# A change to a kernel

A Trainium2 kernel in Tile for eight cores. Each change is traced through the code before it is run; then its result is given, and at the end why.

## The inputs

From the reference program:

~~~python
D_MODEL = 2048
BATCH = 1
SEQ = 256
DEPTH = 1
MIX_WIDTH = D_MODEL
HEAD_DIM = 128
ATTN_WIDTH = MIX_WIDTH // 2
ATTN_HEADS = ATTN_WIDTH // HEAD_DIM
POOL_WIDTH = MIX_WIDTH - ATTN_WIDTH
POOL_WINDOWS = (2, 4, 8, 16)
POOL_GROUPS = len(POOL_WINDOWS)
POOL_GROUP_WIDTH = POOL_WIDTH // POOL_GROUPS
IN_WIDTH = 3 * ATTN_WIDTH + POOL_WIDTH
MOBA_BLOCK = 256
MOBA_TOPK = 3
Q_CHUNK = 64
REL_BUCKETS = 32
REL_MAX_DIST = 1024
D_FF = 256 * ((8 * D_MODEL // 3 + 255) // 256)
CONV_WIDTH = 3
EPS = 1e-6
NEG = -1e30
kernel_name = 'hybrid_moba_pool_convffn'
_drawn_inputs = setup_float32
def setup_float32(seed: int = 0) -> dict:
    key = jax.random.key(0)
    ks = jax.random.split(key, 16)
    f32 = jnp.float32
    nrm = lambda k, shape, s: jax.random.normal(k, shape, f32) * s
    return {
        'x': nrm(ks[0], (BATCH, SEQ, D_MODEL), 1.0),
        'attn_norm_g': 1.0 + nrm(ks[1], (DEPTH, D_MODEL), 0.02),
        'w_in': nrm(ks[2], (DEPTH, D_MODEL, IN_WIDTH), D_MODEL ** -0.5),
        'q_norm_g': 1.0 + nrm(ks[3], (DEPTH, HEAD_DIM), 0.02),
        'k_norm_g': 1.0 + nrm(ks[4], (DEPTH, HEAD_DIM), 0.02),
        'rel_bias': nrm(ks[5], (ATTN_HEADS, REL_BUCKETS), 0.5),
        'pool_w': nrm(ks[6], (DEPTH, POOL_GROUPS, POOL_GROUP_WIDTH, POOL_GROUP_WIDTH), POOL_GROUP_WIDTH ** -0.5),
        'pool_scale': 1.0 + nrm(ks[7], (DEPTH, POOL_WIDTH), 0.1),
        'w_out': nrm(ks[8], (DEPTH, MIX_WIDTH, D_MODEL), MIX_WIDTH ** -0.5),
        'ffn_norm_g': 1.0 + nrm(ks[9], (DEPTH, D_MODEL), 0.02),
        'w_up': nrm(ks[10], (DEPTH, D_MODEL, 2 * D_FF), D_MODEL ** -0.5),
        'conv_w': nrm(ks[11], (DEPTH, CONV_WIDTH, 2 * D_FF), CONV_WIDTH ** -0.5),
        'conv_b': nrm(ks[12], (DEPTH, 2 * D_FF), 0.01),
        'w_down': nrm(ks[13], (DEPTH, D_FF, D_MODEL), D_FF ** -0.5),
    }
def setup_float32(seed=0):
    import zlib
    import numpy as np
    out = dict(_drawn_inputs(seed))
    spreads = {}
    factors = {'attn_norm_g': 4.403, 'q_norm_g': 8.0, 'k_norm_g': 8.0, 'ffn_norm_g': 4.177, 'conv_b': 8.0}
    for name, (base, spread) in spreads.items():
        noise = np.random.default_rng([zlib.crc32(name.encode()), seed]).standard_normal(out[name].shape)
        drawn = base * np.exp(spread * noise) if base else spread * noise
        out[name] = __import__('jax').numpy.asarray(drawn.astype(out[name].dtype))
    for name, factor in factors.items():
        out[name] = (out[name] * factor).astype(out[name].dtype)
    return out
def setup_inputs():
    return {k: jnp.asarray(v).astype(jnp.bfloat16) for k, v in setup_float32(0).items()}
~~~

## The kernel

This version passes the check below.

~~~python
import numpy as np
import ml_dtypes
from concourse import mybir, bass
from concourse.masks import make_identity
ACT = mybir.ActivationFunctionType
ALU = mybir.AluOpType
AX = mybir.AxisListType
BF = mybir.dt.bfloat16
F32 = mybir.dt.float32
F16 = mybir.dt.float16
EPS = 1e-6
D = 2048
FF = 5632
FC = 704
NEG = -1e30
BUCKET_STARTS = list(range(17)) + [21, 27, 35, 46, 59, 77, 99, 128, 166, 216]
def input_shard_spec():
    return {}
def bucket_table():
    tab = np.zeros((33, 384), np.float32)
    for m in range(384):
        dist = 255 - m
        if dist < 0:
            tab[32, m] = 1.0
        else:
            tab[sum(1 for s in BUCKET_STARTS if s <= dist) - 1, m] = 1.0
    return tab.astype(ml_dtypes.bfloat16)
def pool_table():
    tab = np.zeros((4, 256, 256), np.float32)
    for g, w in enumerate((2, 4, 8, 16)):
        for t in range(256):
            lo = max(t + 1 - w, 0)
            tab[g, lo:t + 1, t] = 1.0 / (t + 1 - lo)
            tab[g, t, t] -= 1.0
    return tab.reshape(4 * 256, 256).astype(ml_dtypes.bfloat16)
def kernel(tc, ins, outs):
    nc = tc.nc
    out = outs[0]
    x, w_in, w_out, w_up, w_down = ins["x"], ins["w_in"], ins["w_out"], ins["w_up"], ins["w_down"]
    onehot_d = nc.inline_tensor(bucket_table(), name="bucket_onehot")
    pool_d = nc.inline_tensor(pool_table(), name="pool_mix")
    pid = nc.sync.partition_id()
    grp = pid // 2
    from contextlib import ExitStack
    with ExitStack() as es:
        sb = es.enter_context(tc.sbuf_pool(name="sbuf", bufs=1))
        wk = es.enter_context(tc.sbuf_pool(name="work", bufs=2))
        pp = es.enter_context(tc.psum_pool(name="ps", bufs=1))
        dp = es.enter_context(tc.tile_pool(name="dram", bufs=1, space=bass.MemoryType.DRAM))
        es.enter_context(tc.manual_schedule(engines={
            mybir.EngineType.PE, mybir.EngineType.Activation, mybir.EngineType.DVE,
            mybir.EngineType.Pool, mybir.EngineType.SP}))
        g_pool = sb.tile([128, 8, 256], BF, name="g_pool")
        g_attn = sb.tile([128, 8, 256], BF, name="g_attn")
        g_h = [sb.tile([128, 8, 256], BF, name=f"g_h{m}") for m in range(2)]
        g_ss = sb.tile([128, 256], BF, name="g_ss")
        g_act = [sb.tile([128, 8, 256], BF, name=f"g_act{i}") for i in range(5)]
        g_acth = sb.tile([64, 8, 256], BF, name="g_acth")
        g_out = [sb.tile([128, 8, 256], BF, name=f"g_out{t}") for t in range(2)]
        shared = [g_pool, g_attn, *g_h, g_ss, *g_act, g_acth, *g_out]
        cc = es.enter_context(tc.collective(
            replica_groups=[list(range(8))], shared_outs=[t[:] for t in shared], sems=len(shared)))
        sems = iter(cc.sems)
        def gather(dst, src, pattern="R p f -> S p R f"):
            s = next(sems)
            inc = cc.remote_dma_broadcast_einops(dst[:], src[:], remote_sem=s, repeat=pattern)
            cc.wait_inc(s, inc, acquire=[dst[:]])
        def after(dma, ins):
            tc.add_manual_dep(dma.ins, ins.ins.name, mybir.DependencyInfo(
                mybir.DependencyClass.Sync, mybir.DependencyReason.DATA), reason="load order")
        V, A, T, sp, gp = nc.vector, nc.scalar, nc.tensor, nc.sync, nc.gpsimd
        zero = sb.tile([128, 512], BF, name="zero")
        V.memset(zero[:], 0.0)
        def keep_warm(n, bank):
            pw_ = pp.tile([128, 512], F32, name="pwarm", tag=bank)
            for _ in range(n):
                T.matmul(pw_[:], zero[:, 0:128], zero[:], start=True, stop=True)
        keep_warm(10, "b0")
        grow = sb.tile([16, 128], BF, name="grow")
        gp.dma_start(out=grow[:], in_=ins["attn_norm_g"][0].rearrange("(k p) -> k p", p=128))
        ident = sb.tile([128, 128], BF, name="ident")
        make_identity(nc, ident[:])
        onehot = sb.tile([33, 384], BF, name="onehot")
        gp.dma_start(out=onehot[:], in_=onehot_d[:, :])
        gpid = gp.partition_id()
        ggrp = gpid // 2
        idh = sb.tile([128, 128], F16, name="idh")
        V.tensor_copy(idh[:], ident[:])
        relc = sb.tile([33, 1], BF, name="relc")
        V.memset(relc[:], NEG)
        eps = sb.tile([128, 1], F32, name="eps")
        V.memset(eps[:], EPS)
        warm = sb.tile([128, 1], F32, name="warm")
        A.activation(warm[:], eps[:], ACT.Sqrt)
        ones = sb.tile([128, 128], BF, name="ones")
        V.memset(ones[:], 1.0)
        rows = sb.tile([5, 128], BF, name="rows")
        gp.dma_start(out=rows[0:1, :], in_=ins["q_norm_g"][:, :])
        gp.dma_start(out=rows[1:2, :], in_=ins["k_norm_g"][:, :])
        rv = sb.tile([128, 3], BF, name="rv")
        pb = pp.tile([128, 3], F32, name="pb", tag="b7")
        psg = pp.tile([128, 16], BF, name="psg", tag="b2")
        T.transpose(psg[:], grow[:], ident[0:16, 0:16])
        xs = [sb.tile([128, D], BF, name=f"x{t}") for t in range(2)]
        for t in range(2):
            for c in range(0, D, 1024):
                sp.dma_start(out=xs[t][:, c:c + 1024], in_=x[0, t * 128:(t + 1) * 128, c:c + 1024])
        sp.dma_start(out=relc[0:32, :], in_=ins["rel_bias"][bass.ds(pid, 1), :].rearrange("a (p f) -> (a p) f", f=1))
        xT = sb.tile([128, 16, 256], F16, name="xT")
        ssx = sb.tile([128, 2, 3], F32, name="ssx")
        rms = sb.tile([128, 2], F32, name="rms")
        rinv = sb.tile([128, 2], F32, name="rinv")
        rbf = sb.tile([128, 2], BF, name="rbf")
        fix = sb.tile([128, 2], F32, name="fix")
        rx = sb.tile([128, 2], F32, name="rx")
        epsx = sb.tile([128, 2], F32, name="epsx")
        diag = [sb.tile([128, 128], BF, name=f"diag{t}") for t in range(2)]
        junk = sb.tile([128, 1024], BF, name="junk")
        junk2 = sb.tile([128, 512], BF, name="junk2")
        gT = sb.tile([128, 16], F32, name="gT")
        col = sb.tile([128, 52], F32, name="col")
        def squares(t):
            A.activation(junk[:], xs[t][:, 0:1024], ACT.Square, accum_out=ssx[:, t, 0:1])
            V.scalar_tensor_tensor(junk2[:], xs[t][:, 1024:1536], 1.0, xs[t][:, 1024:1536],
                                   op0=ALU.mult, op1=ALU.mult, accum_out=ssx[:, t, 1:2])
            A.activation(junk[:, 0:512], xs[t][:, 1536:D], ACT.Square, accum_out=ssx[:, t, 2:3])
        def make_diag(t):
            V.tensor_reduce(rms[:, t:t + 1], ssx[:, t, :], axis=AX.X, op=ALU.add)
            A.activation(rms[:, t:t + 1], rms[:, t:t + 1], ACT.Sqrt, bias=eps[:], scale=1.0 / D)
            V.reciprocal(rinv[:, t:t + 1], rms[:, t:t + 1])
            V.tensor_scalar(diag[t][:], ident[:], rinv[:, t:t + 1], None, op0=ALU.mult)
        pts = {}
        PT_BANK = (3, 4, 5, 6, 2, 7, 3, 5)
        def xpose(t, js):
            for j in js:
                pt = pts[t, j] = pp.tile([128, 4, 128], F32, name="pt", tag=f"b{PT_BANK[4 * t + j]}")
                for k in range(4):
                    T.matmul(pt[:, k, :], xs[t][:, (4 * j + k) * 128:(4 * j + k + 1) * 128], diag[t][:],
                             start=k == 0, stop=k == 3)
        def xevac(t, j, eng):
            pt, k0 = pts[t, j], 4 * j
            if eng == "V":
                V.tensor_tensor(xT[:, k0:k0 + 4, t * 128:(t + 1) * 128], pt[:],
                                gT[:, k0:k0 + 4].unsqueeze(2).to_broadcast([128, 4, 128]), op=ALU.mult)
            else:
                for k in range(4):
                    A.activation(xT[:, k0 + k, t * 128:(t + 1) * 128], pt[:, k, :], ACT.Identity,
                                 scale=gT[:, k0 + k:k0 + k + 1])
        pqk = [pp.tile([128, 256], F32, name=f"pqk{t}", tag=f"b{t}") for t in range(2)]
        def proj(t, ks):
            for k in ks:
                T.matmul(pqk[t][:], xT[:, k, t * 128:(t + 1) * 128], wA[:, k, 0:256], start=k == 0, stop=k == 15)
        for c in range(3):
            T.matmul(pb[:, c:c + 1], onehot[:, c * 128:(c + 1) * 128], relc[:], start=c == 0, stop=c == 2)
        squares(0)
        make_diag(0)
        V.tensor_copy(gT[:], psg[:])
        rv_done = V.tensor_copy(rv[:], pb[:])
        strip = dp.tile([1, 384], BF, name="strip")
        strip_done = gp.dma_start(out=strip[0].rearrange("(c p) -> p c", p=128), in_=rv[:])
        gp.dma_start(out=rows[2:3, :], in_=ins["pool_scale"][:, bass.ds(gpid * 128, 128)])
        gp.dma_start(out=rows[3:5, :], in_=ins["ffn_norm_g"][0:1, bass.ds(gpid * 256, 256)].rearrange("a (j c) -> (a j) c", c=128))
        flip = sb.tile([128, 128], BF, name="flip")
        gp.memset(flip[:], 0.0)
        gp.affine_select(out=flip[:], in_=flip[:], compare_op=ALU.not_equal, fill=1.0, base=-127,
                         pattern=[[1, 128]], channel_multiplier=1)
        bias = sb.tile([128, 256], BF, name="bias")
        strip_r = strip[:, :].rearrange("a f -> (a f)")
        gp.dma_start(out=bias[:], in_=bass.AP(strip_r.tensor, strip_r.offset, [[1, 128], [1, 256]]))
        pm = sb.tile([128, 2, 256], BF, name="pm")
        gp.dma_start(out=pm[:], in_=pool_d[bass.ds(ggrp * 256, 256), :].rearrange("(k p) t -> p k t", p=128))
        pw = sb.tile([128, 2, 128], BF, name="pw")
        gp.dma_start(out=pw[:], in_=ins["pool_w"][0].rearrange("g (k p) d -> p (g k) d", p=128)[:, bass.ds(ggrp * 2, 2), bass.ds(gpid % 2 * 128, 128)])
        crow = sb.tile([4, 2, FC], BF, name="crow")
        gp.dma_start(out=crow[0:3, :, :], in_=ins["conv_w"][0].rearrange("i (h f) -> i h f", h=2)[:, :, bass.ds(gpid * FC, FC)])
        gp.dma_start(out=crow[3:4, :, :], in_=ins["conv_b"].rearrange("i (h f) -> i h f", h=2)[:, :, bass.ds(gpid * FC, FC)])
        blk = sb.tile([128, 16], BF, name="blk")
        gp.memset(blk[:], 1.0)
        gp.affine_select(out=blk[:], in_=blk[:], compare_op=ALU.is_ge, fill=0.0, base=0,
                         pattern=[[-8, 16]], channel_multiplier=1)
        gp.affine_select(out=blk[:], in_=blk[:], compare_op=ALU.is_ge, fill=0.0, base=7,
                         pattern=[[8, 16]], channel_multiplier=-1)
        ub = [sb.tile([128, 2, 258], BF, name=f"ub{i}") for i in range(2)]
        for i in range(2):
            gp.memset(ub[i][:, :, 0:2], 0.0)
        wA = sb.tile([128, 16, 640], BF, name="wA")
        wiv = w_in[0].rearrange("(k p) c -> p k c", p=128)
        held = {}
        for k, n in ((0, 4), (4, 4), (8, 4), (12, 2), (14, 2)):
            for s in range(2):
                held[s, k] = sp.dma_start(out=wA[:, k:k + n, s * 128:(s + 1) * 128],
                                          in_=wiv[:, k:k + n, bass.ds(s * 1024 + pid * 128, 128)])
        for k in range(0, 16, 4):
            held[3, k] = sp.dma_start(out=wA[:, k:k + 4, 384:640], in_=wiv[:, k:k + 4, bass.ds(3072 + grp * 256, 256)])
        for k in range(0, 16, 4):
            sp.dma_start(out=wA[:, k:k + 4, 256:384], in_=wiv[:, k:k + 4, bass.ds(2048 + pid * 128, 128)])
        after(held[0, 8], rv_done)
        after(held[3, 4], strip_done)
        xmy = sb.tile([128, 2, 256], BF, name="xmy")
        sp.dma_start(out=xmy[:], in_=x[0].rearrange("(t p) c -> p t c", p=128)[:, :, bass.ds(pid * 256, 256)])
        wO = sb.tile([128, 16, 256], BF, name="wO")
        wov = w_out[0].rearrange("(k p) c -> p k c", p=128)
        for k in (8, 12, 0, 4):
            sp.dma_start(out=wO[:, k:k + 4, :], in_=wov[:, k:k + 4, bass.ds(pid * 256, 256)])
        wU = sb.tile([128, 2, 8, 2 * FC], BF, name="wU")
        wuv = w_up[0].rearrange("(R m p) c -> p m R c", m=2, p=128)
        wUh = sb.tile([128, 2, 8, 128], BF, name="wUh")
        def load_up(c0, cn, m):
            return [sp.dma_start(out=wU[:, m, r:r + 4, h_ * FC + c0:h_ * FC + c0 + cn],
                                 in_=wuv[:, m, r:r + 4, bass.ds(base + pid * FC + c0, cn)])
                    for h_, base in enumerate((0, FF)) for r in range(0, 8, 4)]
        upA0 = load_up(384, 320, 0)
        upA1 = load_up(384, 320, 1)
        upB0 = load_up(0, 384, 0)
        upB1 = load_up(0, 384, 1)
        wD = sb.tile([128, 5, 8, 256], BF, name="wD")
        wDh = sb.tile([64, 8, 256], BF, name="wDh")
        wdv = w_down[0].rearrange("(R q) c -> q R c", q=FC)
        for i in (3, 4, 5, 0, 1, 2):
            if i == 5:
                sp.dma_start(out=wDh[:], in_=wdv[640:704, :, bass.ds(pid * 256, 256)])
                continue
            for r in range(0, 8, 4):
                sp.dma_start(out=wD[:, i, r:r + 4, :], in_=wdv[i * 128:(i + 1) * 128, r:r + 4, bass.ds(pid * 256, 256)])
        xpose(0, range(4))
        squares(1)
        xevac(0, 0, "V")
        make_diag(1)
        xevac(0, 1, "A")
        xevac(0, 2, "V")
        xevac(0, 3, "A")
        proj(0, range(0, 4))
        xpose(1, range(4))
        xevac(1, 0, "V")
        xevac(1, 1, "V")
        xevac(1, 3, "A")
        xevac(1, 2, "V")
        V.tensor_copy(rbf[:], rinv[:])
        V.tensor_tensor(fix[:], rbf[:], rms[:], op=ALU.mult)
        V.reciprocal(rx[:], fix[:])
        V.tensor_tensor(fix[:], fix[:], fix[:], op=ALU.mult)
        V.tensor_scalar(epsx[:], fix[:], EPS, None, op0=ALU.mult)
        proj(0, range(4, 12))
        proj(1, range(0, 12))
        prow = pp.tile([128, 8], BF, name="prow", tag="b3")
        T.transpose(prow[:, 0:5], rows[:], ident[0:5, 0:5])
        V.tensor_copy(col[:, 0:5], prow[:, 0:5])
        V.tensor_scalar(col[:, 0:1], col[:, 0:1], 128.0 ** -0.5, None, op0=ALU.mult)
        for k in (12, 14):
            for t in range(2):
                proj(t, range(k, k + 2))
        def cwc(h_, j, i):
            c = 8 + 4 * (h_ * 5 + j) + i if j < 5 else 48 + i
            return col[:, c:c + 1]
        def cbc(h_, j):
            return cwc(h_, j, 3)
        ppp = [pp.tile([128, 256], F32, name=f"ppp{t}", tag=("b2", "b7")[t]) for t in range(2)]
        def pool_proj(t, ks):
            for k in ks:
                T.matmul(ppp[t][:], xT[:, k, t * 128:(t + 1) * 128], wA[:, k, 384:640], start=k == 0, stop=k == 15)
        qk = sb.tile([128, 2, 2, 128], F16, name="qk")
        vs = sb.tile([128, 2, 128], BF, name="vs")
        ssq = sb.tile([128, 2, 2], F32, name="ssq")
        rqk = sb.tile([128, 2, 2], F32, name="rqk")
        qkT = sb.tile([128, 2, 256], F16, name="qkT")
        pqt = [pp.tile([128, 2, 128], F16, name=f"pqt{t}", tag=("b3", "b6")[t]) for t in range(2)]
        pS = [pp.tile([128, 128 * (t + 1)], F32, name=f"pS{t}", tag=f"b{4 + t}") for t in range(2)]
        P = [sb.tile([128, 128 * (t + 1)], BF, name=f"P{t}") for t in range(2)]
        mx = sb.tile([128, 2], F32, name="mx")
        sm = sb.tile([128, 2], F32, name="sm")
        pPT = [pp.tile([128, 1 + t, 128], BF, name=f"pPT{t}", tag=f"b{t}") for t in range(2)]
        PT = [sb.tile([128, 1 + t, 128], BF, name=f"PT{t}") for t in range(2)]
        paT = [pp.tile([128, 128], F32, name=f"paT{t}", tag=f"b{3 + t}") for t in range(2)]
        aT = sb.tile([128, 256], BF, name="aT")
        ps_ = [sb.tile([128, 256], BF, name=f"p{t}") for t in range(2)]
        pv = pp.tile([128, 2, 128], F32, name="pv", tag="b6")
        pmx = [pp.tile([128, 256], F32, name=f"pmx{c}", tag=("b2", "b7")[c]) for c in range(2)]
        mxT = sb.tile([128, 2, 256], BF, name="mxT")
        pmt = pp.tile([128, 256], F32, name="pmt", tag="b5")
        mT = sb.tile([128, 256], BF, name="mT")
        def v_proj(ks):
            for t in range(2):
                for k in ks:
                    T.matmul(pv[:, t, :], xT[:, k, t * 128:(t + 1) * 128], wA[:, k, 256:384],
                             start=k == 0 and t == 0, stop=k == 15 and t == 1)
        def bias_add(t):
            w = 128 * (t + 1)
            T.matmul(pS[t][:], flip[:], bias[:, 256 - w:256], start=True, stop=False)
        def qk_xpose(t):
            for j in range(2):
                T.transpose(pqt[t][:, j, :], qk[:, t, j, :], idh[:])
            V.tensor_tensor(qkT[:, :, t * 128:(t + 1) * 128], pqt[t][:],
                            col[:, 0:2].unsqueeze(2).to_broadcast([128, 2, 128]), op=ALU.mult)
        def score(t):
            w = 128 * (t + 1)
            T.matmul(pS[t][:], qkT[:, 0, t * 128:(t + 1) * 128], qkT[:, 1, 0:w], start=False, stop=True)
            V.tensor_reduce(mx[:, t:t + 1], pS[t][:], axis=AX.X, op=ALU.max, negate=True)
            A.activation(P[t][:], pS[t][:], ACT.Exp, bias=mx[:, t:t + 1], accum_out=sm[:, t:t + 1])
        def p_xpose(t):
            V.reciprocal(sm[:, t:t + 1], sm[:, t:t + 1])
            V.tensor_scalar(P[t][:], P[t][:], sm[:, t:t + 1], None, op0=ALU.mult)
            for j in range(t + 1):
                T.transpose(pPT[t][:, j, :], P[t][:, j * 128:(j + 1) * 128], ident[:])
            A.copy(PT[t][:], pPT[t][:])
        for t in range(2):
            for j in range(2):
                A.activation(junk[:, 0:128], pqk[t][:, j * 128:(j + 1) * 128], ACT.Square, accum_out=ssq[:, t, j:j + 1])
            A.activation(rqk[:, t, :], ssq[:, t, :], ACT.Sqrt, bias=epsx[:, t:t + 1], scale=1.0 / 128)
            V.reciprocal(rqk[:, t, :], rqk[:, t, :])
            V.tensor_tensor(qk[:, t, :, :], pqk[t][:].rearrange("p (j d) -> p j d", j=2),
                            rqk[:, t, :].unsqueeze(2).to_broadcast([128, 2, 128]), op=ALU.mult)
        A.activation(warm[:], eps[:], ACT.Exp)
        pool_proj(0, range(0, 4))
        pool_proj(1, range(0, 4))
        qk_xpose(0)
        pool_proj(0, range(4, 8))
        qk_xpose(1)
        bias_add(0)
        bias_add(1)
        pool_proj(1, range(4, 8))
        score(0)
        pool_proj(0, range(8, 12))
        score(1)
        pool_proj(1, range(8, 12))
        p_xpose(0)
        pool_proj(0, range(12, 16))
        p_xpose(1)
        pool_proj(1, range(12, 16))
        A.activation(ps_[0][:], ppp[0][:], ACT.Identity, scale=rx[:, 0:1])
        V.tensor_scalar(ps_[1][:], ppp[1][:], rx[:, 1:2], None, op0=ALU.mult)
        v_proj(range(0, 4))
        v_proj(range(4, 8))
        for c in range(2):
            T.matmul(pmx[c][:], ps_[0][:, c * 128:(c + 1) * 128], pm[:, 0, :], start=True, stop=False)
            T.matmul(pmx[c][:, 128:256], ps_[1][:, c * 128:(c + 1) * 128], pm[:, 1, 128:256], start=False, stop=True)
        A.copy(mxT[:, 0, :], pmx[0][:])
        V.tensor_copy(mxT[:, 1, :], pmx[1][:])
        v_proj(range(8, 12))
        for c in range(2):
            T.matmul(pmt[:], pw[:, c, :], mxT[:, c, :], start=c == 0, stop=c == 1)
        mT_done = V.tensor_scalar(mT[:], pmt[:], col[:, 2:3], None, op0=ALU.mult)
        gather(g_pool, mT)
        v_proj(range(12, 16))
        keep_warm(2, "b0")
        A.activation(vs[:, 0, :], pv[:, 0, :], ACT.Identity, scale=rx[:, 0:1])
        V.tensor_scalar(vs[:, 1, :], pv[:, 1, :], rx[:, 1:2], None, op0=ALU.mult)
        for t in range(2):
            for j in range(t + 1):
                T.matmul(paT[t][:], vs[:, j, :], PT[t][:, j, :], start=j == 0, stop=j == t)
        A.copy(aT[:, 0:128], paT[0][:])
        aT_done = V.tensor_copy(aT[:, 128:256], paT[1][:])
        gather(g_attn, aT)
        A.activation(warm[:], eps[:], ACT.Sqrt)
        after(upA0[2], aT_done)
        pcr = pp.tile([128, 64], BF, name="pcr", tag="b0")
        for h_ in range(2):
            for j in range(5):
                c = 8 + 4 * (h_ * 5 + j)
                T.transpose(pcr[:, c:c + 4], crow[:, h_, j * 128:(j + 1) * 128], ident[0:4, 0:4])
            T.transpose(pcr[h_ * 64:h_ * 64 + 64, 48:52], crow[:, h_, 640:704], ident[0:4, 0:4])
        V.tensor_copy(col[:, 8:52], pcr[:, 8:52])
        keep_warm(2, "b1")
        px = [pp.tile([128, 256], F32, name=f"px{m}", tag=f"b{6 + m}") for m in range(2)]
        hs = [sb.tile([128, 256], BF, name=f"hs{m}") for m in range(2)]
        x1b = [sb.tile([128, 256], BF, name=f"x1b{m}") for m in range(2)]
        sq = [sb.tile([128, 256], BF, name=f"sq{m}") for m in range(2)]
        for m in range(2):
            for t in range(2):
                T.matmul(px[m][:, t * 128:(t + 1) * 128], xmy[:, t, m * 128:(m + 1) * 128], ident[:], start=t == 0, stop=False)
        for m in range(2):
            for r in range(8):
                T.matmul(px[m][:], wO[:, 8 + r, m * 128:(m + 1) * 128], g_pool[:, r, :], start=False, stop=False)
            if m == 0:
                keep_warm(2, "b1")
            for r in range(8):
                T.matmul(px[m][:], wO[:, r, m * 128:(m + 1) * 128], g_attn[:, r, :], start=False, stop=r == 7)
            hs_done = V.tensor_scalar(hs[m][:], px[m][:], col[:, 3 + m:4 + m], None, op0=ALU.mult)
            gather(g_h[m], hs[m])
            A.activation(sq[m][:], px[m][:], ACT.Square)
        pss = pp.tile([16, 256], F32, name="pss", tag="b6")
        for m in range(2):
            A.copy(x1b[m][:], px[m][:])
        for m in range(2):
            T.matmul(pss[:], blk[:], sq[m][:], start=m == 0, stop=m == 1)
        ssp = sb.tile([16, 256], BF, name="ssp")
        V.tensor_copy(ssp[:], pss[:])
        gather(g_ss, ssp, "R p f -> S (R p) f")
        after(upA1[0], hs_done)
        def half_cols(m):
            for h_ in range(2):
                V.tensor_copy(wUh[:, m, :, h_ * 64:h_ * 64 + 64], wU[:, m, :, h_ * FC + 640:h_ * FC + 704])
        pu = [pp.tile([128, 2, 256], F32, name=f"pu{i}", tag=f"b{i}") for i in range(6)]
        def up(i, m, hs_=(0, 1)):
            for h_ in hs_ if i < 5 else (0,):
                for r in range(8):
                    wt = wU[:, m, r, h_ * FC + i * 128:h_ * FC + (i + 1) * 128] if i < 5 else wUh[:, m, r, :]
                    T.matmul(pu[i][:, h_, :], wt, g_h[m][:, r, :], start=m == 0 and r == 0 and h_ == 0,
                             stop=m == 1 and r == 7 and (h_ == 1 or i == 5))
        r2 = sb.tile([128, 256], F32, name="r2")
        act = [sb.tile([128, 256], BF, name=f"act{i}") for i in range(5)] + [sb.tile([64, 256], BF, name="acth")]
        def finish(q, i):
            nh = 2 if i < 5 else 1
            u = ub[q % 2]
            V.tensor_tensor(u[:, 0:nh, 2:258], pu[i][:, 0:nh, :], r2[:].unsqueeze(1).to_broadcast([128, nh, 256]), op=ALU.mult)
            y = wk.tile([128, 2, 256], BF, name="y", tag="y")
            z = wk.tile([128, 2, 256], BF, name="z", tag="z")
            for h_ in range(nh):
                A.activation(y[:, h_, :], u[:, h_, 2:258], ACT.Identity, bias=cbc(h_, i), scale=cwc(h_, i, 2))
                A.activation(z[:, h_, :], u[:, h_, 1:257], ACT.Identity, scale=cwc(h_, i, 1))
                V.scalar_tensor_tensor(y[:, h_, :], u[:, h_, 0:256], cwc(h_, i, 0), y[:, h_, :], op0=ALU.mult, op1=ALU.add)
                V.tensor_tensor(y[:, h_, :], y[:, h_, :], z[:, h_, :], op=ALU.add)
            sg = wk.tile([128, 256], BF, name="sg", tag="sg")
            if i < 5:
                A.activation(sg[:], y[:, 0, :], ACT.Silu)
                V.tensor_tensor(act[i][:], sg[:], y[:, 1, :], op=ALU.mult)
                gather(g_act[i], act[i])
            else:
                yv = wk.tile([64, 256], BF, name="yv", tag="yv")
                A.copy(yv[:], y[64:128, 0, :])
                A.activation(sg[0:64, :], y[0:64, 0, :], ACT.Silu)
                V.tensor_tensor(act[5][:], sg[0:64, :], yv[:], op=ALU.mult)
                gather(g_acth, act[5])
        half_cols(0)
        up(3, 0, (0,))
        up(4, 0, (0,))
        up(3, 0, (1,))
        up(4, 0, (1,))
        up(5, 0)
        pssb = pp.tile([128, 256], F32, name="pssb", tag="b7")
        T.matmul(pssb[:], ones[:], g_ss[:], start=True, stop=True)
        A.activation(r2[:], pssb[:], ACT.Sqrt, bias=eps[:], scale=1.0 / D)
        V.reciprocal(r2[:], r2[:])
        A.activation(warm[:], eps[:], ACT.Silu)
        half_cols(1)
        up(3, 1)
        finish(0, 3)
        up(4, 1)
        finish(1, 4)
        up(5, 1)
        finish(2, 5)
        up(0, 0)
        up(1, 0)
        up(0, 1)
        finish(3, 0)
        up(2, 0)
        up(1, 1)
        finish(4, 1)
        up(2, 1)
        finish(5, 2)
        po = [pp.tile([128, 256], F32, name=f"po{t}", tag=f"b{6 + t}") for t in range(2)]
        ob = [sb.tile([128, 256], BF, name=f"ob{t}") for t in range(2)]
        def down(t, tiles):
            ts_ = slice(t * 128, (t + 1) * 128)
            for i in tiles:
                for r in range(8):
                    lhs, rhs = (g_act[i][:, r, ts_], wD[:, i, r, :]) if i < 5 else (g_acth[:, r, ts_], wDh[:, r, :])
                    T.matmul(po[t][:], lhs, rhs, start=False, stop=i == 2 and r == 7)
        for t in range(2):
            for m in range(2):
                T.matmul(po[t][:, m * 128:(m + 1) * 128], x1b[m][:, t * 128:(t + 1) * 128], ident[:], start=m == 0, stop=False)
        down(0, (3, 4))
        down(1, (3, 4))
        down(0, (5,))
        down(1, (5,))
        down(0, (0, 1, 2))
        down(1, (0, 1, 2))
        for t in range(2):
            ob_done = V.tensor_copy(ob[t][:], po[t][:])
            gather(g_out[t], ob[t])
        for t in range(2):
            st = sp.dma_start(out=out[0, t * 128:(t + 1) * 128, :], in_=g_out[t][:].rearrange("p r c -> p (r c)"))
            if t == 0:
                after(st, ob_done)
~~~

## The check

Each version is built for the chip and then run in the instruction-level simulator with its race detector on. The run must end, and the outputs must be finite and agree with the reference within bounds. A version can fail by a data race, a semaphore race, a deadlock, NaN or inf, wrong values, a read of memory that it has not written, or a refusal by the build. The simulator fills memory that was never written with NaN and refuses most reads of bytes that still belong to an earlier tile. Tile gives a tile its slot at its first write; tiles of one tag take their slots in the order in which the code first writes them, while other ready work may be reordered; a deadlock over slots is found when the kernel is built.

## Change 1, to the kernel above

~~~diff
--- before.py
+++ after.py
@@ -152,6 +152,10 @@
                 T.matmul(pqk[t][:], xT[:, k, t * 128:(t + 1) * 128], wA[:, k, 0:256], start=k == 0, stop=k == 15)
         for c in range(3):
             T.matmul(pb[:, c:c + 1], onehot[:, c * 128:(c + 1) * 128], relc[:], start=c == 0, stop=c == 2)
+        ppp = [pp.tile([128, 256], F32, name=f"ppp{t}", tag=("b2", "b7")[t]) for t in range(2)]
+        def pool_proj(t, ks):
+            for k in ks:
+                T.matmul(ppp[t][:], xT[:, k, t * 128:(t + 1) * 128], wA[:, k, 384:640], start=k == 0, stop=k == 15)
         squares(0)
         make_diag(0)
         V.tensor_copy(gT[:], psg[:])
@@ -186,16 +190,16 @@
         wA = sb.tile([128, 16, 640], BF, name="wA")
         wiv = w_in[0].rearrange("(k p) c -> p k c", p=128)
         held = {}
+        for k in range(0, 16, 4):
+            held[3, k] = sp.dma_start(out=wA[:, k:k + 4, 384:640], in_=wiv[:, k:k + 4, bass.ds(3072 + grp * 256, 256)])
         for k, n in ((0, 4), (4, 4), (8, 4), (12, 2), (14, 2)):
             for s in range(2):
                 held[s, k] = sp.dma_start(out=wA[:, k:k + n, s * 128:(s + 1) * 128],
                                           in_=wiv[:, k:k + n, bass.ds(s * 1024 + pid * 128, 128)])
         for k in range(0, 16, 4):
-            held[3, k] = sp.dma_start(out=wA[:, k:k + 4, 384:640], in_=wiv[:, k:k + 4, bass.ds(3072 + grp * 256, 256)])
-        for k in range(0, 16, 4):
             sp.dma_start(out=wA[:, k:k + 4, 256:384], in_=wiv[:, k:k + 4, bass.ds(2048 + pid * 128, 128)])
-        after(held[0, 8], rv_done)
-        after(held[3, 4], strip_done)
+        after(held[3, 12], rv_done)
+        after(held[0, 4], strip_done)
         xmy = sb.tile([128, 2, 256], BF, name="xmy")
         sp.dma_start(out=xmy[:], in_=x[0].rearrange("(t p) c -> p t c", p=128)[:, :, bass.ds(pid * 256, 256)])
         wO = sb.tile([128, 16, 256], BF, name="wO")
@@ -229,7 +233,7 @@
         xevac(0, 1, "A")
         xevac(0, 2, "V")
         xevac(0, 3, "A")
-        proj(0, range(0, 4))
+        pool_proj(0, range(0, 4))
         xpose(1, range(4))
         xevac(1, 0, "V")
         xevac(1, 1, "V")
@@ -240,24 +244,39 @@
         V.reciprocal(rx[:], fix[:])
         V.tensor_tensor(fix[:], fix[:], fix[:], op=ALU.mult)
         V.tensor_scalar(epsx[:], fix[:], EPS, None, op0=ALU.mult)
-        proj(0, range(4, 12))
-        proj(1, range(0, 12))
+        ps_ = [sb.tile([128, 256], BF, name=f"p{t}") for t in range(2)]
+        pmx = [pp.tile([128, 256], F32, name=f"pmx{c}", tag=("b4", "b6")[c]) for c in range(2)]
+        mxT = sb.tile([128, 2, 256], BF, name="mxT")
+        pmt = pp.tile([128, 256], F32, name="pmt", tag="b5")
+        mT = sb.tile([128, 256], BF, name="mT")
+        pool_proj(0, range(4, 16))
+        A.activation(ps_[0][:], ppp[0][:], ACT.Identity, scale=rx[:, 0:1])
+        pool_proj(1, range(0, 16))
+        A.activation(ps_[1][:], ppp[1][:], ACT.Identity, scale=rx[:, 1:2])
         prow = pp.tile([128, 8], BF, name="prow", tag="b3")
         T.transpose(prow[:, 0:5], rows[:], ident[0:5, 0:5])
         V.tensor_copy(col[:, 0:5], prow[:, 0:5])
         V.tensor_scalar(col[:, 0:1], col[:, 0:1], 128.0 ** -0.5, None, op0=ALU.mult)
-        for k in (12, 14):
-            for t in range(2):
-                proj(t, range(k, k + 2))
+        proj(0, range(0, 4))
+        proj(1, range(0, 4))
+        for c in range(2):
+            T.matmul(pmx[c][:], ps_[0][:, c * 128:(c + 1) * 128], pm[:, 0, :], start=True, stop=False)
+            T.matmul(pmx[c][:, 128:256], ps_[1][:, c * 128:(c + 1) * 128], pm[:, 1, 128:256], start=False, stop=True)
+        A.copy(mxT[:, 0, :], pmx[0][:])
+        V.tensor_copy(mxT[:, 1, :], pmx[1][:])
+        proj(0, range(4, 8))
+        proj(1, range(4, 8))
+        for c in range(2):
+            T.matmul(pmt[:], pw[:, c, :], mxT[:, c, :], start=c == 0, stop=c == 1)
+        V.tensor_scalar(mT[:], pmt[:], col[:, 2:3], None, op0=ALU.mult)
+        gather(g_pool, mT)
+        for t in range(2):
+            proj(t, range(8, 16))
         def cwc(h_, j, i):
             c = 8 + 4 * (h_ * 5 + j) + i if j < 5 else 48 + i
             return col[:, c:c + 1]
         def cbc(h_, j):
             return cwc(h_, j, 3)
-        ppp = [pp.tile([128, 256], F32, name=f"ppp{t}", tag=("b2", "b7")[t]) for t in range(2)]
-        def pool_proj(t, ks):
-            for k in ks:
-                T.matmul(ppp[t][:], xT[:, k, t * 128:(t + 1) * 128], wA[:, k, 384:640], start=k == 0, stop=k == 15)
         qk = sb.tile([128, 2, 2, 128], F16, name="qk")
         vs = sb.tile([128, 2, 128], BF, name="vs")
         ssq = sb.tile([128, 2, 2], F32, name="ssq")
@@ -272,17 +291,10 @@
         PT = [sb.tile([128, 1 + t, 128], BF, name=f"PT{t}") for t in range(2)]
         paT = [pp.tile([128, 128], F32, name=f"paT{t}", tag=f"b{3 + t}") for t in range(2)]
         aT = sb.tile([128, 256], BF, name="aT")
-        ps_ = [sb.tile([128, 256], BF, name=f"p{t}") for t in range(2)]
-        pv = pp.tile([128, 2, 128], F32, name="pv", tag="b6")
-        pmx = [pp.tile([128, 256], F32, name=f"pmx{c}", tag=("b2", "b7")[c]) for c in range(2)]
-        mxT = sb.tile([128, 2, 256], BF, name="mxT")
-        pmt = pp.tile([128, 256], F32, name="pmt", tag="b5")
-        mT = sb.tile([128, 256], BF, name="mT")
-        def v_proj(ks):
-            for t in range(2):
-                for k in ks:
-                    T.matmul(pv[:, t, :], xT[:, k, t * 128:(t + 1) * 128], wA[:, k, 256:384],
-                             start=k == 0 and t == 0, stop=k == 15 and t == 1)
+        pv = [pp.tile([128, 128], F32, name=f"pv{t}", tag=("b2", "b7")[t]) for t in range(2)]
+        def v_proj(t, ks):
+            for k in ks:
+                T.matmul(pv[t][:], xT[:, k, t * 128:(t + 1) * 128], wA[:, k, 256:384], start=k == 0, stop=k == 15)
         def bias_add(t):
             w = 128 * (t + 1)
             T.matmul(pS[t][:], flip[:], bias[:, 256 - w:256], start=True, stop=False)
@@ -310,40 +322,21 @@
             V.tensor_tensor(qk[:, t, :, :], pqk[t][:].rearrange("p (j d) -> p j d", j=2),
                             rqk[:, t, :].unsqueeze(2).to_broadcast([128, 2, 128]), op=ALU.mult)
         A.activation(warm[:], eps[:], ACT.Exp)
-        pool_proj(0, range(0, 4))
-        pool_proj(1, range(0, 4))
-        qk_xpose(0)
-        pool_proj(0, range(4, 8))
-        qk_xpose(1)
         bias_add(0)
         bias_add(1)
-        pool_proj(1, range(4, 8))
+        v_proj(0, range(0, 12))
+        qk_xpose(0)
+        v_proj(0, range(12, 16))
+        qk_xpose(1)
         score(0)
-        pool_proj(0, range(8, 12))
         score(1)
-        pool_proj(1, range(8, 12))
+        A.activation(vs[:, 0, :], pv[0][:], ACT.Identity, scale=rx[:, 0:1])
+        v_proj(1, range(0, 16))
+        V.tensor_scalar(vs[:, 1, :], pv[1][:], rx[:, 1:2], None, op0=ALU.mult)
         p_xpose(0)
-        pool_proj(0, range(12, 16))
+        keep_warm(2, "b6")
         p_xpose(1)
-        pool_proj(1, range(12, 16))
-        A.activation(ps_[0][:], ppp[0][:], ACT.Identity, scale=rx[:, 0:1])
-        V.tensor_scalar(ps_[1][:], ppp[1][:], rx[:, 1:2], None, op0=ALU.mult)
-        v_proj(range(0, 4))
-        v_proj(range(4, 8))
-        for c in range(2):
-            T.matmul(pmx[c][:], ps_[0][:, c * 128:(c + 1) * 128], pm[:, 0, :], start=True, stop=False)
-            T.matmul(pmx[c][:, 128:256], ps_[1][:, c * 128:(c + 1) * 128], pm[:, 1, 128:256], start=False, stop=True)
-        A.copy(mxT[:, 0, :], pmx[0][:])
-        V.tensor_copy(mxT[:, 1, :], pmx[1][:])
-        v_proj(range(8, 12))
-        for c in range(2):
-            T.matmul(pmt[:], pw[:, c, :], mxT[:, c, :], start=c == 0, stop=c == 1)
-        mT_done = V.tensor_scalar(mT[:], pmt[:], col[:, 2:3], None, op0=ALU.mult)
-        gather(g_pool, mT)
-        v_proj(range(12, 16))
-        keep_warm(2, "b0")
-        A.activation(vs[:, 0, :], pv[:, 0, :], ACT.Identity, scale=rx[:, 0:1])
-        V.tensor_scalar(vs[:, 1, :], pv[:, 1, :], rx[:, 1:2], None, op0=ALU.mult)
+        keep_warm(1, "b6")
         for t in range(2):
             for j in range(t + 1):
                 T.matmul(paT[t][:], vs[:, j, :], PT[t][:, j, :], start=j == 0, stop=j == t)
@@ -380,11 +373,6 @@
         pss = pp.tile([16, 256], F32, name="pss", tag="b6")
         for m in range(2):
             A.copy(x1b[m][:], px[m][:])
-        for m in range(2):
-            T.matmul(pss[:], blk[:], sq[m][:], start=m == 0, stop=m == 1)
-        ssp = sb.tile([16, 256], BF, name="ssp")
-        V.tensor_copy(ssp[:], pss[:])
-        gather(g_ss, ssp, "R p f -> S (R p) f")
         after(upA1[0], hs_done)
         def half_cols(m):
             for h_ in range(2):
@@ -420,9 +408,14 @@
                 A.activation(sg[0:64, :], y[0:64, 0, :], ACT.Silu)
                 V.tensor_tensor(act[5][:], sg[0:64, :], yv[:], op=ALU.mult)
                 gather(g_acth, act[5])
+        up(3, 0, (0,))
+        for m in range(2):
+            T.matmul(pss[:], blk[:], sq[m][:], start=m == 0, stop=m == 1)
+        ssp = sb.tile([16, 256], BF, name="ssp")
+        V.tensor_copy(ssp[:], pss[:])
+        gather(g_ss, ssp, "R p f -> S (R p) f")
+        up(4, 0, (0,))
         half_cols(0)
-        up(3, 0, (0,))
-        up(4, 0, (0,))
         up(3, 0, (1,))
         up(4, 0, (1,))
         up(5, 0)
~~~

### Trace

1. The diff, hunk by hunk.
- Hunk 1: `ppp` (tags `b2`, `b7`, one bank each) and `pool_proj` are defined earlier, before `squares(0)`.
- Hunk 2: on SP the four `held[3, k]` loads of `wA[:, :, 384:640]` go before the q/k loads. The manual edges become `after(held[3, 12], rv_done)` and `after(held[0, 4], strip_done)`.
- Hunk 3: between the two `xpose` calls, `proj(0, range(0, 4))` (bank `b0`) becomes `pool_proj(0, range(0, 4))` (bank `b2`).
- Hunk 4: the rest of the pool branch, with `ps_`, `pmx` (now `b4`, `b6`), `mxT`, `pmt` (`b5`), `mT` and the `g_pool` gather, comes ahead of most of q/k. The old `ppp` definition goes.
- Hunk 5: `pv` splits into two tiles on `b2` and `b7`; `v_proj` takes `t`.
- Hunk 6: the attention order is rewritten, and `keep_warm` uses `b6`.
- Hunks 7 and 8: the `pss`/`ssp`/`g_ss` block moves after the first `up(3, 0, (0,))`; `half_cols(0)` moves below `up(4, 0, (0,))`.

2. Hunk 1 alone. Allocation is at first write, so the earlier `pp.tile` calls hold nothing yet. `wA` is named inside a function body and is bound further down, before the first call of `pool_proj`. This closes by the position of `wA = sb.tile(...)`.

3. Hunk 2. Can an edge block its own source? `rv_done` needs `pb`, which needs `onehot` (a gpsimd load), `relc` and PE. The `rel_bias` load into `relc` is issued on SP before every `wA` load, so holding `held[3, 12]` does not hold it. `strip_done` is a gpsimd DMA reading `rv`, which follows `rv_done`. The gpsimd work ahead of it needs no `wA`. Keys `(3, 12)` and `(0, 4)` both exist: the loops produce k = 0, 4, 8, 12 and 0, 4, 8, 12, 14. No cycle here.

4. Hunk 3, bank `b2`. Its tiles are taken from the constants. `PT_BANK = (3, 4, 5, 6, 2, 7, 3, 5)` is untouched, and the tag is `f"b{PT_BANK[4 * t + j]}"`.
- t=0: j=0..3 give b3, b4, b5, b6.
- t=1: j=0 gives index 4, which is b2; j=1 gives b7; j=2 gives b3; j=3 gives b5.

The pool is `bufs=1`, so one tile of a tag is live at a time. First writes on `b2` in the new code order are:
- `psg` (the transpose of `grow`),
- `ppp[0]`, by `pool_proj(0, range(0, 4))`,
- `pts[1, 0]`, by `xpose(1, range(4))`,
- `pv[0]`, then `pu[2]`.

Before the change the order was `psg`, `pts[1, 0]`, `ppp[0]`, with `pts[1, 0]` written and evacuated before any `pool_proj`. The change swaps the middle two.

5. Is `ppp[0]` free when `pts[1, 0]` needs the bank? The accessors of `ppp[0]` are matmuls k=0..3 (hunk 3), matmuls k=4..15 in `pool_proj(0, range(4, 16))` (hunk 4), and the reader `A.activation(ps_[0][:], ppp[0][:], ACT.Identity, scale=rx[:, 0:1])`. The slot is released only after that reader. PE's text order is:
- `pool_proj(0, range(0, 4))`, k=0, 1, 2, 3, where k=0 has `start=True`,
- `xpose(1, range(4))`, whose first matmul goes into `pts[1, 0]`,
- `pool_proj(0, range(4, 16))`, where k=15 has `stop=True`.

The first matmul of `xpose(1, ...)` waits for the release of `ppp[0]`. The release waits for matmuls that stand behind it on PE. `tc.manual_schedule` lists PE, Activation, DVE, Pool and SP, so each engine follows the written order, and PE has no other instruction that would free the slot.

6. Could reordering break that cycle if PE were allowed to run k=4..15 first? The reader also needs `rx[:, 0:1]`. On DVE, `V.reciprocal(rx[:], fix[:])` is written after `xevac(1, 0, "V")`, which reads `pts[1, 0]`. So DVE closes a second loop: `xevac(1, 0)` waits for `pts[1, 0]`, which waits for `ppp[0]`, whose reader waits for `rx`, which stands behind `xevac(1, 0)`. On Activation, `xevac(1, 3, "A")` also stands before the reader and reads `pts[1, 3]`, which is written later in the same `xpose(1)` call. Three engines would all have to leave their written order, and `manual_schedule` names all three. `pts[1, 0]` cannot go ahead of `ppp[0]` either, since the tiles of a tag are first written in code order. The suspicion is followed to a failure: a slot deadlock.

7. Do the other three `xpose(1)` tiles show the same problem?
- `b7`: `pb` (read by `rv_done`), `pts[1, 1]`, then `ppp[1]`, first written in hunk 4 after the evacuation.
- `b3`: `pts[0, 0]`, `pts[1, 2]`, `prow`; `pts[0, 0]` is evacuated by `xevac(0, 0, "V")` earlier.
- `b5`: `pts[0, 2]`, `pts[1, 3]`, `pmt`; `xevac(0, 2, "V")` frees the first.

These close. Only index 4 of `PT_BANK` collides with the moved call.

8. Hunk 4 banks. `pmx[0]` on `b4` follows `pts[0, 1]`, and `pS[0]` follows `pmx[0]`, read by `A.copy(mxT[:, 0, :], ...)` earlier. `pmx[1]` on `b6` follows `pts[0, 3]`, and `pqt[1]` follows the DVE copy of `pmx[1]`. `pmt` on `b5` is read into `mT` before `bias_add(1)` writes `pS[1]`. `col[:, 2:3]` is written by the `prow` copy before `mT` reads it. `proj` covers k as 0–3, 4–7 and 8–15 for each t, all sixteen.

9. Hunks 5 and 6. `pv[0]` takes `b2` after `ppp[0]`'s reader, and `pv[1]` takes `b7` after `ppp[1]`'s reader. Each is its own bank, so `start=k == 0` clears no other open group; the Trainium skill's PSUM page says that flag clears bits over the whole bank in the written quadrants. Both `keep_warm` tiles on `b6` come after `qk_xpose(1)` reads `pqt[1]`. `px[0]` follows on `b6`.

10. Hunks 7 and 8. `pss` on `b6` is written after `hs`, `sq` and `x1b` have read `px[0]`. `up(3, 0, (0,))` uses `b3`, whose `paT[0]` is read by `A.copy(aT[:, 0:128], ...)` earlier. `wUh` is filled by `half_cols(0)` before `up(5, 0)`. `pssb` reads `g_ss` after the moved gather. The gather count stays 11 and its order is unchanged. Nothing here fails.

11. Weighing. One fault was found, and it holds on every schedule that keeps the written order: `ppp[0]` occupies `b2` half accumulated while `xpose(1)` asks for `b2`, with the release behind it on PE and again behind it on DVE through `rx`. No data can be wrong before that, because a deadlock over slots is found when the kernel is built, before anything runs. The forecast is a deadlock over slots, found when the kernel is built.

Verdict before the run: it deadlocks (chance of passing: 3 in 100).

### Result

The version deadlocked.

~~~text
concourse.bass_interp.DeadlockException: Deadlock detected!
Tile pt_327 (needed by I-328, InstMatmult from kernel.py::138) is waiting for a slot of tag 'b2' of pool 'ps' (bufs=1); all of that tag's slots are held by ppp0_192.
If the tiles on a line above must be live at the same time, raise bufs= for their tag or give some of them another tag.
Core 0, ins I-259, InstDMACopy from kernel.py::213 deadlocked waiting for instruction I-542, InstTensorCopy from kernel.py::344 to complete in instruction I-259
Core 0, ins I-260, InstDMACopy from kernel.py::213 deadlocked waiting for instruction I-259, InstDMACopy from kernel.py::213 to start in instruction I-260
Core 0, ins I-261, InstDMACopy from kernel.py::213 deadlocked waiting for instruction I-614, InstTensorScalarPtr from kernel.py::370 to complete in instruction I-261
Core 0, ins I-261, InstDMACopy from kernel.py::213 deadlocked waiting for instruction I-260, InstDMACopy from kernel.py::213 to start in instruction I-261
Core 0, ins I-267, InstDMACopy from kernel.py::213 deadlocked waiting for instruction I-266, InstDMACopy from concourse/k
~~~

## Trying a fix

Steps 4 and 5 found this fault: `pt_327`, needed by I-328, is `pts[1, 0]`, and `ppp0_192` is `ppp[0]`, which holds `b2`. The repair must give `pts[1, 0]` a bank free during `xpose(1)`; `b1` is unused until `pqk[1]`, and this keeps the early pool matmuls.

~~~diff
--- before.py
+++ after.py
@@ -131,5 +131,5 @@
             V.tensor_scalar(diag[t][:], ident[:], rinv[:, t:t + 1], None, op0=ALU.mult)
         pts = {}
-        PT_BANK = (3, 4, 5, 6, 2, 7, 3, 5)
+        PT_BANK = (3, 4, 5, 6, 1, 7, 3, 5)
         def xpose(t, js):
             for j in js:
~~~

`b2` now goes `psg`, `ppp[0]`, `pv[0]`, `pu[2]`, and `b1` goes `pts[1, 0]`, `pqk[1]`, `pPT[1]`, the two `keep_warm` tiles on `b1`, `pu[1]`. `xevac(1, 0, "V")` needs nothing of `ppp[0]` and stands before the first `proj(1, ...)`, so both loops open. The PSUM total stays eight banks. The other tags recount in order, and the moved gather keeps its place among eleven. What remains is a race or wait that the build deadlock hid, which weighs little. Chance of passing: 90 in 100.

The patched version passed the check.

The run confirms that the deadlock is gone and that nothing behind it fails the check; the patched version was not run on a chip. The patch cures the fault, adds no order beyond the turns on `b1`, and gives up no part of the change. The forecast's "among eleven" is false: there are 13 gathers, and the moved one is still fifth. No single hunk was tested alone.

## Why change 1 failed

The deciding rule is that a `bufs=1` tag passes to its next tile only after the last use of the current one, while `manual_schedule` keeps each engine in written order. Here the first matmul of `xpose(1, range(4))` waits for `ppp[0]` to give up `b2`, and the matmuls k=4..15 into `ppp[0]` stand behind that matmul on PE. The rule comes from the code and the message.

In the passing kernel the only matmuls between the two `xpose` calls were those of `proj(0, range(0, 4))` on `b0`, and `ppp[0]` took `b2` only after `pts[1, 0]` was evacuated.

On a chip. The build stops while the instructions are being ordered, so no program exists and nothing reaches a chip.

The trace in hindsight. The forecast was right, by the real cause. Step 4 decided it by computing index 4 as `b2` and listing the first writes on that tag; steps 5 and 6 closed the cycle on PE and DVE. One count in step 10 is false: there are 13 gathers, not 11, one for each of the 13 tiles in `shared` (`g_pool`, `g_attn`, two `g_h`, `g_ss`, five `g_act`, `g_acth`, two `g_out`). Their order is unchanged, as the step says, and the forecast does not rest on the count. The run does not test step 6, which asked whether PE might run the later matmuls first: `manual_schedule` keeps PE in written order, so that step rests on the code. The patched version keeps all the other lines of the change, so its pass supports step 3 on the manual edges and the closings of steps 7 to 10, apart from that count.

To carry over. When the first write of a tile is moved ahead of another tile of the same `bufs=1` tag, list the tag's first writes in code order. Then check that no remaining use of the earlier tile, and nothing that such a use waits for, has to wait for the next tile's first write, either for its data or because it stands behind it on an engine that keeps written order.
